# A change to a kernel

A Trainium2 kernel in Tile. Each change is traced through the code before it is run; then its result is given, and at the end why.

## The inputs

From the reference program:

~~~python
D_MODEL = 1024
BATCH = 1
SEQ = 512
DEPTH = 1
CHUNK = 64
Q_BLOCK = 128
SB_HEADS = 8
SB_HEAD_DIM = 64
SB_WIDTH = SB_HEADS * SB_HEAD_DIM
HG_HEADS = 4
HG_HEAD_DIM = 128
HG_WIDTH = HG_HEADS * HG_HEAD_DIM
N_BRANCH = 2
D_FF = 4 * D_MODEL
IN_COLS = 3 * SB_WIDTH + 4 * HG_WIDTH + N_BRANCH * D_MODEL
EPS = 1e-6
DEPTH_2 = 2
GRID_W = 64
CTX_LEN = 256
N_MIXERS = 2
N_A = (DEPTH_2 + 1) // 2
N_B = DEPTH_2 // 2
MLA_HEADS = 8
QK_NOPE = 128
QK_ROPE = 64
V_DIM = 128
QK_DIM = QK_NOPE + QK_ROPE
Q_LORA = 384
KV_LORA = 256
ROPE_THETA = 10000.0
GM_CHUNK = 128
GM_GROUPS = 8
GM_HALF = 2 * D_MODEL
GM_GROUP_DIM = GM_HALF // GM_GROUPS
FFN_HIDDEN = 4 * D_MODEL
N_MOD = 6
_drawn_inputs = setup_inputs
def setup_inputs(seed=0):
    out = dict(first_inputs(seed))
    for name, value in second_inputs(seed + 1).items():
        if name != "x":
            out[name + "_2"] = value
    return out
def setup_inputs(seed=0):
    import zlib
    import numpy as np
    out = dict(_drawn_inputs(seed))
    spreads = {}
    factors = {'b_gate': 6.064,
     'lb_logits': 2.766,
     'hg_norm_g': 3.349,
     'ctx_2': 4.913,
     'norm_mix_g_2': 3.259,
     'mla_q_a_norm_2': 8.0,
     'mla_kv_a_norm_2': 8.0,
     'mla_q_norm_2': 8.0,
     'mla_k_norm_2': 8.0,
     'gm_ln_g_2': 5.454,
     'gm_ln_b_2': 24.207,
     'gm_bs_2': 5.698,
     'norm_ffn_g_2': 4.561}
    for name, (base, spread) in spreads.items():
        noise = np.random.default_rng([zlib.crc32(name.encode()), seed]).standard_normal(out[name].shape)
        drawn = base * np.exp(spread * noise) if base else spread * noise
        out[name] = __import__('jax').numpy.asarray(drawn.astype(out[name].dtype))
    for name, factor in factors.items():
        out[name] = (out[name] * factor).astype(out[name].dtype)
    return out
~~~

## The kernel

This version passes the check below. Parts that the changes do not touch are left out, as marked.

~~~python
from contextlib import ExitStack, contextmanager
import numpy as np
import concourse.bass as bass
import concourse.tile as tile
from concourse import mybir
F32 = mybir.dt.float32
F32R = mybir.dt.float32r
BF16 = mybir.dt.bfloat16
U32 = mybir.dt.uint32
I32 = mybir.dt.int32
AF = mybir.ActivationFunctionType
ALU = mybir.AluOpType
AX = mybir.AxisListType
PSUM = bass.MemoryType.PSUM
T = 512
TC = 256
EPS = 1e-6
ORDER = ("S0", "H0", "S1", "S2", "H1", "S3", "H2", "G0", "H3", "G1")
LEVELS = (64, 32, 16, 8, 4, 2, 1)
COLS = (
    ("g1", 8), ("bg", 16), ("lba", 4), ("lbb", 4), ("hgg", 4), ("g2", 8), ("gf", 8),
    ("ab0", 48), ("ab1", 48), ("nm0", 8), ("nm1", 8), ("nf0", 8), ("nf1", 8),
    ("qan", 3), ("kvan", 2), ("qnn", 1), ("qnp", 1), ("knn", 1), ("knp", 1), ("lng", 16), ("lnb", 16),
)
COL = {}
_at = 0
for _n, _w in COLS:
    COL[_n] = _at
    _at += _w
NCOL = _at
class Kernel:
    def __init__(self, ctx, tc, aps, tap=None):
        self.ctx, self.tc, self.nc, self.a = ctx, tc, tc.nc, aps
        self.tap = tap or (lambda *x: None)
    def S(self, n=T, dt=F32, name="t"):
        return self.sp.tile([128, n], dt, tag="s", name=name)
    def F(self, n=T, dt=F32, name="f", tag="f"):
        return self.fp.tile([128, n], dt, tag=tag, name=name, bufs=self.tags.get(tag))
    def P(self, name="ps"):
        return self.pp.tile([128, 512], F32, tag="ps", name=name)
    def O(self, name="po"):
        return self.pp.tile([128, 512], F32, tag="po", name=name)
    def Q(self, name="pq", tag="pq"):
        return self.pq.tile([128, 512], F32, tag=tag, name=name, bufs=self.banks[tag])
    @contextmanager
    def phase(self, name, banks, **tags):
        tc = self.tc
        with tc.tile_pool(name=f"f{name}", bufs=1, reuse_waits="tile") as self.fp, ExitStack() as es:
            self.tags, self.banks = tags, banks
            self.pq = es.enter_context(tc.tile_pool(name=f"q{name}", bufs=1, space=PSUM, reuse_waits="tile"))
            yield
    def col(self, name, i=0):
        c = COL[name] + i
        return self.cols[:, c:c + 1]
    def tt(self, out, a, b, op, eng=None):
        (eng or self.nc.vector).tensor_tensor(out=out, in0=a, in1=b, op=op)
    def stt(self, out, a, s, b, op0, op1, eng=None):
        (eng or self.nc.vector).scalar_tensor_tensor(out=out, in0=a, scalar=s, in1=b, op0=op0, op1=op1)
    def act(self, out, x, func, scale=1.0, bias=0.0, **k):
        self.nc.scalar.activation(out=out, in_=x, func=func, scale=scale, bias=bias, **k)
    def split_into(self, hi, lo, x, gain=None):
        nc = self.nc
        if gain is None:
            nc.scalar.copy(hi, x)
            self.tt(lo, x, hi.bitcast(F32), ALU.subtract)
        else:
            self.act(hi, x, AF.Copy, scale=gain)
            self.stt(lo, x, gain, hi.bitcast(F32), ALU.mult, ALU.subtract)
    def split(self, x, gain=None, n=T, tag=None):
        if tag is None:
            hi, lo = self.S(n, F32R, "hi"), self.S(n, F32R, "lo")
        else:
            hi, lo = self.F(n, F32R, "hi", tag), self.F(n, F32R, "lo", tag)
        self.split_into(hi, lo, x, gain)
        return hi, lo
    def wload(self, src):
        n = src.shape[-1]
        raw = self.wp.tile([128, 1024], F32, tag="wr", name="wr")[:, :n]
        self.last_load = self.nc.sync.dma_start(raw, src)
        hi = self.wp.tile([128, 1024], F32R, tag="wh", name="wh")[:, :n]
        lo = self.wp.tile([128, 1024], F32R, tag="wl", name="wl")[:, :n]
        self.split_into(hi, lo, raw)
        return hi, lo
    def wsplit(self, w, k, c=128):
        hi, lo = w
        return [(hi[:, i * c:(i + 1) * c], lo[:, i * c:(i + 1) * c]) for i in range(k)]
    def mm3(self, out, ls, rs, start=True, stop=True):
        n = len(ls)
        for i, ((lh, ll), (rh, rl)) in enumerate(zip(ls, rs)):
            self.nc.tensor.matmul(out, lh, rh, start=start and i == 0, stop=False)
            self.nc.tensor.matmul(out, lh, rl, start=False, stop=False)
            self.nc.tensor.matmul(out, ll, rh, start=False, stop=stop and i == n - 1)
    def mm(self, out, l, r, start=True, stop=True):
        self.nc.tensor.matmul(out, l, r, start=start, stop=stop)
    def recip(self, out, x):
        self.nc.vector.reciprocal(out=out, in_=x)
    class Sum:
        def __init__(self, k, n=T):
            self.k, self.n, self.acc = k, n, None
        def add(self, x, gain=1.0):
            k = self.k
            sq = k.S(self.n, name="sq")
            k.act(sq, x, AF.Square, scale=gain)
            if self.acc is None:
                self.acc = sq
            else:
                k.tt(self.acc, self.acc, sq, ALU.add)
    def small(self, n=8, dt=F32, name="c"):
        return self.cp.tile([128, 16], dt, tag="c", name=name)[:, :n]
    def sums(self, acc, n=T, bank=None):
        ps = (bank or self.P)()
        for t in range(n // 128):
            self.mm(ps[:, 2 * t:2 * t + 2], acc[:, 128 * t:128 * t + 128], self.ones[:, 0:2])
        return ps[:, :n // 64]
    def rsqrt(self, out, x, d):
        v = self.nc.vector
        a = self.small(16, name="ra")[:, :x.shape[1]]
        b = self.small(16, name="rb")[:, :x.shape[1]]
        v.tensor_scalar(out=a, in0=x, scalar1=1.0 / d, scalar2=EPS, op0=ALU.mult, op1=ALU.add)
        v.tensor_scalar(out=out.bitcast(I32), in0=a.bitcast(I32), scalar1=-0.5, scalar2=1597463007.0, op0=ALU.mult,
                        op1=ALU.add)
        for _ in range(3):
            self.tt(b, out, out, ALU.mult)
            self.stt(b, b, -0.5, a, ALU.mult, ALU.mult)
            self.stt(out, b, 1.5, out, ALU.add, ALU.mult)
    def spread(self, c, n=T, bank=None):
        k = n // 128
        d = self.S(n, name="diag")
        self.tt(d.rearrange("p (k c) -> p k c", c=128), self.ident[:, None, :].to_broadcast([128, k, 128]),
                c.rearrange("p (k two) -> p k two", two=2)[:, :, 0:1].to_broadcast([128, k, 128]), ALU.mult)
        ps = (bank or self.P)()
        self.mm(ps[:, :n], self.ones, d)
        return ps[:, :n]
    def rstd(self, acc, d, n=T, bank=None):
        c = self.small()[:, :n // 64]
        self.rsqrt(c, self.sums(acc, n, bank), d)
        return self.spread(c, n, bank)
    def mod_gain(self, norm, m, which):
        o = self.kp.tile([128, 8], F32, tag=f"mg{self.uid}", name="mg")
        self.uid += 1
        sc = m[:, 8 * which:8 * which + 8]
        c = COL[norm]
        self.stt(o, sc, 1.0, self.cols[:, c:c + 8], ALU.add, ALU.mult)
        return o
    def modulated(self, xs, r, gains, shifts, n=T, tags=None):
        out = []
        for k in range(8):
            t = self.S(n, name="mod")
            self.stt(t, xs[k], gains[:, k:k + 1], r, ALU.mult, ALU.mult)
            hi, lo = ((self.S(n, F32R, "hl") if tags is None else self.F(n, F32R, "hl", tags[(2 * k + i) % len(tags)]))
                      for i in range(2))
            self.act(hi, t, AF.Identity, bias=shifts[:, k:k + 1])
            self.stt(lo, t, shifts[:, k:k + 1], hi.bitcast(F32), ALU.add, ALU.subtract)
            out.append((hi, lo))
        return out
    def ada_begin(self):
        nc, a = self.nc, self.a
        self.sc = []
        for i in range(2):
            t = self.F(1024, F32, "silu", "silu")
            nc.sync.dma_start(t, a["cc"][i:i + 1, :].to_broadcast([128, 1024]))
            for j in range(2):
                v = t[:, j * 512:(j + 1) * 512]
                s = self.S(name="sg")
                self.act(s, v, AF.Sigmoid)
                self.tt(v, v, s, ALU.mult)
            self.sc.append(t)
    def ada(self, layer, lo, hi):
        nc = self.nc
        for n in range(lo, hi):
            w = self.wp.tile([128, 1024], F32, tag="wr", name="ada")
            nc.sync.dma_start(w, self.a["ada"][layer, n])
            outs = [(self.m[layer], self.sc[0])]
            if layer == 0 and n < 16:
                outs.append((self.m[2], self.sc[1]))
            for m, s in outs:
                d = self.F(1024, BF16, "adaj", "adaj")
                nc.vector.scalar_tensor_tensor(out=d, in0=w, scalar=1.0, in1=s, op0=ALU.mult, op1=ALU.mult,
                                               accum_out=m[:, n:n + 1])
        c = COL[f"ab{layer}"]
        for m in ([self.m[0]] if layer == 0 else [self.m[1]]):
            self.tt(m[:, lo:hi], m[:, lo:hi], self.cols[:, c + lo:c + hi], ALU.add)
        if layer == 0 and lo < 16:
            h = min(hi, 16)
            self.tt(self.m[2][:, lo:h], self.m[2][:, lo:h], self.cols[:, c + lo:c + h], ALU.add)
    def mlp(self, w1, w2, xs, add, scale=None, extra=None, final=None):
        step = [0]
        def ff1(g):
            r = []
            for j in range(8):
                w = self.wload(w1[g * 8 + j])
                ps = self.O() if j % 2 else self.P()
                self.mm3(ps, self.wsplit(w, 8), xs)
                t = self.F(name="relu", tag="relu")
                if scale is None:
                    self.nc.vector.tensor_scalar(out=t, in0=ps, scalar1=0.0, scalar2=None, op0=ALU.max)
                else:
                    self.stt(t, ps, 0.0, scale(), ALU.max, ALU.mult)
                self.act(t, t, AF.Square)
                r.append(self.split(t, tag="f"))
                if extra:
                    extra(step[0])
                    step[0] += 1
            return r
        def ff2(g, acts):
            for m in range(8):
                w = self.wload(w2[g * 8 + m])
                ps = self.Q()
                self.mm3(ps, self.wsplit(w, 8), acts)
                add(m, ps, g == 3)
                if extra:
                    extra(step[0])
                    step[0] += 1
        acts = ff1(0)
        for g in range(4):
            nx = ff1(g + 1) if g < 3 else None
            ff2(g, acts)
            acts = nx
    def run(self):
        nc, tc, ctx, a = self.nc, self.tc, self.ctx, self.a
        self.uid = 0
        self.kp = kp = ctx.enter_context(tc.tile_pool(name="const", bufs=1))
        self.wp = ctx.enter_context(tc.tile_pool(name="w", bufs=3))
        self.sp = ctx.enter_context(tc.tile_pool(name="s", bufs=30))
        self.cp = ctx.enter_context(tc.tile_pool(name="c", bufs=12))
        self.dp = ctx.enter_context(tc.tile_pool(name="d", bufs=1, space=bass.MemoryType.DRAM))
        self.pp = ctx.enter_context(tc.tile_pool(name="ps", bufs=2, space=PSUM))
        self.cols = kp.tile([128, NCOL], F32, tag="cols", name="cols")
        nc.sync.dma_start(self.cols, a["cols"])
        self.ones = kp.tile([128, 128], F32, tag="ones", name="ones")
        nc.vector.memset(self.ones, 1.0)
        self.eps = kp.tile([128, 1], F32, tag="eps", name="eps")
        nc.vector.memset(self.eps, EPS)
        self.ident = kp.tile([128, 128], F32, tag="ident", name="ident")
        nc.sync.dma_start(self.ident, a["ident"])
        self.m = m0, m1, mc = [kp.tile([128, 48], F32, tag=f"m{i}", name="m") for i in range(3)]
        with self.phase("a", dict(wT=3, o=1), xs=16, qv=8, sb=7, hg=16, hm=3, gate=4, lb=1):
            self.mixer_one()
        with self.phase("b", dict(pq=4), f=34, relu=3, silu=2, adaj=2):
            self.mlp_one()
        with self.phase("c", dict(pl=2, pc=1, o=1), cs=2, ckv0=4, ckv1=4, v=16, qz=4, qn=5, k0=8, k1=6, kp0=4, kp1=2, pt=4,
                        pr=4, sm=4, rq=2):
            self.mla(m0, mc)
        with self.phase("d", dict(pq=4), f=34, relu=3, silu=2, adaj=2):
            self.mla_out(m0)
            self.tap("x2", self.x)
            self.modulated_mlp(0, m0)
        self.tap("x3", self.x)
        with self.phase("e", dict(pq=4), f=38, big=3, st=4, mv=4, rv=4, b=2):
            self.gmlp(m1)
        self.tap("x4", self.x)
        with self.phase("f", dict(pq=4), f=40, relu=4):
            self.modulated_mlp(1, m1)
    def mlp_one(self):
        nc, a, h = self.nc, self.a, self.x
        xs = [self.split(h[m], self.col("g2", m)) for m in range(8)]
        self.tap("h", h)
        ssq, r2 = self.ss, []
        def scale():
            if not r2:
                r = self.S(name="rstd")
                nc.scalar.copy(r, self.rstd(ssq.acc, 1024))
                r2.append(r)
            return r2[0]
        self.ada_begin()
        s1, s2 = self.Sum(self), self.Sum(self)
        def add(m, ps, last):
            self.tt(h[m], h[m], ps, ALU.add)
            if last:
                s1.add(h[m])
                s2.add(h[m], self.col("gf", m))
        def extra(i):
            if 4 <= i < 52:
                self.ada(0, i - 4, i - 3)
        self.mlp(a["ff1"], a["ff2"], xs, add, scale, extra)
        self.tap("h2", h)
        c1, c2 = self.small(), self.small()
        p2 = self.sums(s2.acc)
        self.rsqrt(c1, self.sums(s1.acc), 1024)
        self.tt(c2, c1, p2, ALU.mult)
        self.tt(c2, c2, c1, ALU.mult)
        c3 = self.small()
        self.rsqrt(c3, c2, 1024)
        self.tt(c3, c3, c1, ALU.mult)
        self.h, self.c1, self.c2 = h, c1, c3
    def mixer_one(self):
        nc, tc, a = self.nc, self.tc, self.a
        xs, ssq = [], self.Sum(self)
        for k in range(8):
            x = self.S(name="x")
            nc.sync.dma_start(x, a["xT"][k])
            xs.append(self.split(x, self.col("g1", k), tag="xs"))
            ssq.add(x)
        state = {}
        def norm():
            if not state:
                state["r"] = self.S(name="rstd")
                nc.scalar.copy(state["r"], self.rstd(ssq.acc, 1024))
            return state["r"]
        def feat(m, name="u", tag="f"):
            w = self.wload(a["w_in"][m])
            ps = self.P()
            self.mm3(ps, self.wsplit(w, 8), xs)
            t = self.F(name=name, tag=tag)
            self.tt(t, ps, norm(), ALU.mult)
            return t
        qz = [self.F(T, F32R, "qz", "qv") for _ in range(4)]
        vz = [self.F(T, F32R, "vz", "qv") for _ in range(4)]
        for i in range(4):
            nc.gpsimd.memset((qz[i][64:128] if i < 2 else qz[i][0:64]).bitcast(F32), 0.0)
            o = 64 if i < 2 else 0
            nc.gpsimd.memset(vz[i].rearrange("p (t c) -> p t c", c=128)[:, :, o:o + 64].bitcast(F32), 0.0)
        osb, ohg, part, merged = [], [], [], []
        self.hgrn_begin()
        def gated(b, m, o, w, tag):
            t = feat(28 + 8 * b + m, "gate", tag)
            self.act(t, t, AF.Sigmoid, bias=self.col("bg", 8 * b + m))
            ps = self.Q("pg", "wT")
            self.mm3(ps, self.wsplit(self.wload(a[w][m]), 4), o)
            self.tt(t, t, ps, ALU.mult)
            return t
# ... lines 322 to 338 left out
        self.x, self.ss = [], self.Sum(self)
# ... lines 340 to 408 left out
        small = self.F(16, name="small", tag="lb")
# ... lines 410 to 421 left out
    def hgrn(self, h, f, iv, q, g):
# ... lines 423 to 430 left out
        self.act(k, f, AF.Sigmoid, scale=-1.0)
# ... lines 432 to 441 left out
        f2 = self.S(name="f2")
# ... lines 443 to 474 left out
        for l in range(8):
            ps = self.O("sc")
            if l < 7:
                w = LEVELS[l]
                x = self.F(name="x", tag="hg")
                B = lambda y: y.rearrange("p (c t) -> p c t", t=2 * w)
                ref = B(b)[:, :, w - 1:w].to_broadcast([128, T // (2 * w), w])
                self.tt(B(x)[:, :, 0:w], ref, B(b)[:, :, 0:w], ALU.subtract, nc.gpsimd)
                self.tt(B(x)[:, :, w:], B(b)[:, :, w:], ref, ALU.subtract, nc.gpsimd)
                self.act(x, x, AF.Exp)
                self.tt(B(x)[:, :, 0:w], B(x)[:, :, 0:w], B(k)[:, :, 0:w], ALU.mult)
                self.tt(B(x)[:, :, w:], B(x)[:, :, w:], B(q)[:, :, w:], ALU.mult)
                ls = rs = x
            else:
                ls, rs = k, q
            for j in range(4):
                c = slice(128 * j, 128 * j + 128)
                self.mm(ps[:, c], ls[:, c], rs[:, c])
            nc.vector.copy_predicated(C3(sT), masks[l], C3(ps))
        o = self.O("o")
        for j in range(4):
            c = slice(128 * j, 128 * j + 128)
            self.mm(o[:, c], v[j], sT[:, c], stop=j == 0)
            if j:
                self.mm(o[:, c], st[:, 128 * j - 128:128 * j], qe[:, c], start=False)
        self.tap(f"ohr{h}", [o])
        ss = self.Sum(self)
        ss.add(o)
        oo = self.S(name="oo")
        self.act(oo, o, AF.Copy, scale=self.col("hgg", h))
        self.tt(oo, oo, self.rstd(ss.acc, 128, bank=self.O), ALU.mult)
        self.tt(oo, oo, g, ALU.mult)
        self.tap(f"ohg{h}", [oo])
        return oo
    def residual(self, m, ps, gate):
        self.stt(self.x[m], ps, gate, self.x[m], ALU.mult, ALU.add)
    def modulated_mlp(self, layer, m):
        nc, a = self.nc, self.a
        r = self.rstd(self.ss.acc, 1024)
        xs = self.modulated(self.x, r, self.mod_gain(f"nf{layer}", m, 4), m[:, 24:32])
        self.ss = self.Sum(self)
        if layer == 0:
            self.ada_begin()
        def add(i, ps, last):
            self.residual(i, ps, m[:, 40 + i:41 + i])
            if last:
                if layer == 0:
                    self.ss.add(self.x[i])
                else:
                    nc.sync.dma_start(a["out"][i], self.x[i])
        def extra(i):
            if layer == 0 and 4 <= i < 52:
                self.ada(1, i - 4, i - 3)
        self.mlp(a["f1"][layer], a["f2"][layer], xs, add, None, extra)
    def mla(self, m, mc):
        nc, a = self.nc, self.a
        gs = self.mod_gain("nm0", m, 1)
        gh = self.kp.tile([128, 8], F32, tag="gh", name="gh")
        self.tt(gh, gs, self.cols[:, COL["gf"]:COL["gf"] + 8], ALU.mult)
        r = self.spread(self.c2)
        xs = self.modulated(self.h, r, gh, m[:, 0:8], tags=["pt"] * 4 + ["k0"] * 8 + ["kp0"] * 4)
        r = self.spread(self.c1)
        self.saved = self.dp.tile([8, 128, T], F32, tag="saved", name="saved")
        for k in range(8):
            self.stt(self.h[k], self.h[k], self.col("gf", k), r, ALU.mult, ALU.mult)
            nc.sync.dma_start(self.saved[k], self.h[k])
        self.tap("y1", self.h)
# ... lines 542 to 545 left out
        sel = self.kp.tile([128, 8], F32, tag="sel", name="sel")
        nc.sync.dma_start(sel, a["sel"])
        swap = [(i + 16) % 32 for i in range(32)]
        def rope(x):
            s = self.S(name="rot")
            nc.vector.stream_shuffle(s, x, swap)
            self.tt(s, s, sin, ALU.mult, nc.gpsimd)
            self.tt(x, x, cos, ALU.mult)
            self.tt(x, x, s, ALU.add)
        cq, ss = [], self.Sum(self)
        for i in range(3):
            w = self.wload(a["wq_a"][i])
            ps = self.P()
            self.mm3(ps, self.wsplit(w, 8), xs)
            ss.add(ps)
            cq.append(self.split(ps, self.col("qan", i)))
        rcq = self.kp.tile([128, 8], F32, tag="rcq", name="rcq")
        self.rsqrt(rcq, self.sums(ss.acc), 384)
        rb = rcq.rearrange("p (t two) -> p t two", two=2)[:, :, 0:1].to_broadcast([128, 4, 2])
        NS = (T, TC)
        def keys(xs, z):
            n = NS[z]
            raw, ss = [], self.Sum(self, n)
            for i in range(2):
                w = self.wload(a["wkv_a"][i])
                ps = self.P()
                self.mm3(ps[:, :n], self.wsplit(w, 8), xs)
                ss.add(ps[:, :n])
                t = self.S(n, name="ckv")
                self.act(t, ps[:, :n], AF.Copy, scale=self.col("kvan", i))
                raw.append(t)
            w = self.wload(a["wkv_a"][2])
            ps = self.P()
            self.mm3(ps[:, :n], self.wsplit(w, 8), xs)
            pe, pe2 = self.F(n, name="pe", tag=f"pe{z}"), self.F(n, name="pe2", tag=f"pz{z}")
            self.act(pe2, ps[:, :n], AF.Square)
            self.act(pe, ps[:, :n], AF.Copy, scale=self.col("knp"))
            r = self.rstd(ss.acc, 256, n)
            c = []
            for i in range(2):
                self.tt(raw[i], raw[i], r, ALU.mult)
                c.append(self.split(raw[i], n=n, tag=f"ckv{z}"))
            if z == 0:
# ... lines 589 to 605 left out
        H = lambda x: x.rearrange("p (h c) -> p h c", h=2)
        def prepare(p):
# ... lines 608 to 635 left out
            I = self.ident[:, None, :]
# ... lines 637 to 706 left out
        def attend(vs, kn, kpe, qn, q4, rq):
            for h in range(2):
                o = self.Q("o", "o")
                for half in range(2):
# ... lines 711 to 738 left out
                    for j in range(0, 6, 2):
                        ps = self.O(name="pT")
                        for b in range(2):
                            for i in range(2):
                                at = 256 * b + 128 * i
                                nc.tensor.transpose(ps[:, at:at + 128],
                                                    probs[i][:, 128 * (j + b):128 * (j + b) + 128], self.ident)
                        pt = self.split(ps, tag="pt")
                        c = slice(128 * h, 128 * h + 128)
                        for b in range(2):
                            v = vs[j + b]
                            self.mm3(o[:, 256 * half:256 * half + 256], [(v[0][:, c], v[1][:, c])],
                                     [(H(pt[0])[:, b], H(pt[1])[:, b])], start=j + b == 0, stop=j + b == 5)
                self.tap(f"om{len(self.o)}", [o])
                r = self.S(name="o")
                nc.scalar.copy(r, o)
                self.o.append(r)
        now = prepare(0)
        for p in range(4):
            nxt = prepare(p + 1) if p < 3 else None
            attend(*now)
            now = nxt
    def mla_out(self, m):
        nc = self.nc
        o = [self.split(x, tag="f") for x in self.o]
        self.ss, self.x = self.Sum(self), []
        for i in range(8):
            w = self.wload(self.a["wo"][i])
            ps = self.P()
            self.mm3(ps, self.wsplit(w, 8), o)
            x = self.S(name="x")
            nc.sync.dma_start(x, self.saved[i])
            self.x.append(x)
            self.residual(i, ps, m[:, 16 + i:17 + i])
            self.ss.add(x)
    def gmlp(self, m):
        nc, a = self.nc, self.a
        r = self.rstd(self.ss.acc, 1024)
        xs = self.modulated(self.x, r, self.mod_gain("nm1", m, 1), m[:, 0:8])
        ws = self.F(1024, name="ws", tag="big")
        nc.sync.dma_start(ws, a["gws"])
        bs = self.F(1024, name="bs", tag="big")
        nc.sync.dma_start(bs, a["gbs"].to_broadcast([128, 1024]))
        rs = self.F(1024, name="rs", tag="big")
        for i in range(2):
            ps = self.P()
            self.mm(ps, self.ones, ws[:, 512 * i:512 * i + 512])
            nc.scalar.copy(rs[:, 512 * i:512 * i + 512], ps)
        v = [[None] * 4 for _ in range(4)]
        st = [self.F(24, name="st", tag="st") for t in range(4)]
        for n in range(4):
            ps = [self.Q() for _ in range(4)]
            for kp in range(4):
                hi, lo = self.wload(a["gw_v"][n, kp])
                for t in range(4):
                    for i in range(2):
                        xh, xl = xs[2 * kp + i]
                        c = slice(128 * t, 128 * t + 128)
                        self.mm3(ps[t], [(xh[:, c], xl[:, c])],
                                 [(hi[:, 512 * i:512 * i + 512], lo[:, 512 * i:512 * i + 512])],
                                 start=kp == 0 and i == 0, stop=kp == 3 and i == 1)
            for t in range(4):
                v[t][n] = self.F(name="v")
                self.act(v[t][n], ps[t], AF.Gelu)
                nc.vector.bn_stats(out=st[t][:, 6 * n:6 * n + 6], in_=v[t][n])
        for t in range(4):
            mv = self.F(2, name="mv", tag="mv")
            nc.vector.bn_aggr(out=mv, in_=st[t])
            s = self.F(2, name="rv", tag="rv")
            self.rsqrt(s[:, 0:1], mv[:, 1:2], 1)
            for n in range(4):
                nc.vector.tensor_scalar(out=v[t][n], in0=v[t][n], scalar1=mv[:, 0:1], scalar2=s[:, 0:1],
                                        op0=ALU.subtract, op1=ALU.mult)
        um = []
        for c in range(16):
            w = self.wload(a["gw_u"][c])
            ps = self.P()
            self.mm3(ps, self.wsplit(w, 8), xs)
            u = self.S(name="gu")
            self.act(u, ps, AF.Gelu)
            g = c // 2
            gs = slice(128 * g, 128 * g + 128)
            pm = self.Q()
            for t in range(4):
                self.mm(pm[:, 128 * t:128 * t + 128], v[t][c // 4][:, 128 * (c % 4):128 * (c % 4) + 128], ws[:, gs])
            b = self.F(128, name="b", tag="b")
            self.stt(b, rs[:, gs], self.col("lnb", c), bs[:, gs], ALU.mult, ALU.add)
            t = self.S(name="mx")
            t3, p3 = (y.rearrange("p (n q) -> p n q", q=128) for y in (t, pm))
            self.stt(t3, p3, self.col("lng", c), b[:, None, :].to_broadcast([128, 4, 128]), ALU.mult, ALU.add)
            self.tt(u, u, t, ALU.mult)
            self.tap(f"um{c}", [u])
            um.append(self.split(u, tag="f"))
        self.ss = self.Sum(self)
        for i in range(8):
            ps = self.P()
            for g in range(2):
                w = self.wload(a["gw_o"][i, g])
                self.mm3(ps, self.wsplit(w, 8), um[8 * g:8 * g + 8], start=g == 0, stop=g == 1)
            self.residual(i, ps, m[:, 16 + i:17 + i])
            self.ss.add(self.x[i])
def _stat(w):
    k, m = w.shape
    return w.reshape(k // 128, 128, m // 128, 128).transpose(2, 1, 0, 3).reshape(m // 128, 128, k)
def _mov(w):
    k, n = w.shape
    return w.reshape(k // 256, 2, 128, n // 512, 512).transpose(3, 0, 2, 1, 4).reshape(n // 512, k // 256, 128, 1024)
def _down(w):
    return w.reshape(4, 8, 128, 8, 128).transpose(0, 3, 2, 1, 4).reshape(32, 128, 1024)
def _rope():
    half = 32
    inv = (np.float32(10000.0) ** (-np.arange(0, half, 2, dtype=np.float32) / np.float32(half))).astype(np.float32)
    row = np.repeat(np.arange(T // 64, dtype=np.float32), 64)
    col = np.tile(np.arange(64, dtype=np.float32), T // 64)
    ar, ac = row[:, None] * inv, col[:, None] * inv
    ang = np.concatenate([ar, ar, ac, ac], axis=1)
    sign = np.where((np.arange(64) // 16) % 2 == 0, -1.0, 1.0).astype(np.float32)
    return np.tile(np.cos(ang).T, (2, 1)), np.tile((np.sin(ang) * sign).T, (2, 1))
def layout(i):
    d = {}
    d["xT"] = i["x"][0].T.reshape(8, 128, T)
    d["ctxT"] = i["ctx_2"][0].T.reshape(8, 128, TC)
    d["w_in"] = _stat(i["w_in"][0])
    d["w_osb"], d["w_ohg"], d["w_out"] = (_stat(i[n][0]) for n in ("w_o_sb", "w_o_hg", "w_out"))
    d["ff1"], d["ff2"] = _stat(i["w_ff1"][0]), _down(i["w_ff2"][0])
    d["cc"] = np.stack([i["c_2"][0], i["c_ctx_2"]])
    d["ada"] = i["ada_w_2"].transpose(0, 2, 1).reshape(2, 48, 128, 1024)
# ... lines 866 to 886 left out
    vec = dict(g1=i["norm1_g"][0], bg=i["b_gate"][0], lba=lb[0], lbb=lb[1], hgg=i["hg_norm_g"][0],
# ... lines 888 to 890 left out
               qnn=qn[:128], qnp=np.tile(qn[128:], 2), knn=kn[:128], knp=np.tile(kn[128:], 2),
# ... lines 892 to 895 left out
    lo = np.arange(128) < 64
# ... lines 897 to 902 left out
def kernel(**inputs):
# ... lines 904 to 907 left out
    aps = {n[3:]: nc.dram_tensor(n, x.shape, mybir.dt.from_np(x.dtype), kind="ExternalInput").ap()
           for n, x in arrays.items()}
    aps["out"] = nc.dram_tensor("out_T", (8, 128, T), F32, kind="ExternalOutput").ap()
# ... lines 911 to 916 left out
~~~

## The check

Each version is built for the chip and then run in the instruction-level simulator with its race detector on. The run must end, and the outputs must be finite and agree with the reference within bounds. A version can fail by a data race, a semaphore race, a deadlock, NaN or inf, wrong values, a read of memory that it has not written, or a refusal by the build. The simulator fills memory that was never written with NaN and refuses most reads of bytes that still belong to an earlier tile. Tile gives a tile its slot at its first write; tiles of one tag take their slots in the order in which the code first writes them, while other ready work may be reordered; a deadlock over slots is found when the kernel is built.

## Change 1, to the kernel above

~~~diff
--- before.py
+++ after.py
@@ -16,6 +16,7 @@
 TC = 256
 EPS = 1e-6
 ORDER = ("S0", "H0", "S1", "S2", "H1", "S3", "H2", "G0", "H3", "G1")
+HALF = (slice(0, TC), slice(TC, T))
 LEVELS = (64, 32, 16, 8, 4, 2, 1)
 COLS = (
     ("g1", 8), ("bg", 16), ("lba", 4), ("lbb", 4), ("hgg", 4), ("g2", 8), ("gf", 8),
@@ -28,6 +29,8 @@
     COL[_n] = _at
     _at += _w
 NCOL = _at
+def cut(rs, c):
+    return [(h[:, c], l[:, c]) for h, l in rs]
 class Kernel:
     def __init__(self, ctx, tc, aps, tap=None):
         self.ctx, self.tc, self.nc, self.a = ctx, tc, tc.nc, aps
@@ -73,14 +76,24 @@
             hi, lo = self.F(n, F32R, "hi", tag), self.F(n, F32R, "lo", tag)
         self.split_into(hi, lo, x, gain)
         return hi, lo
-    def wload(self, src):
+    def wraw(self, src):
         n = src.shape[-1]
         raw = self.wp.tile([128, 1024], F32, tag="wr", name="wr")[:, :n]
         self.last_load = self.nc.sync.dma_start(raw, src)
+        return raw
+    def wload(self, src):
+        n = src.shape[-1]
+        raw = self.wraw(src)
         hi = self.wp.tile([128, 1024], F32R, tag="wh", name="wh")[:, :n]
         lo = self.wp.tile([128, 1024], F32R, tag="wl", name="wl")[:, :n]
         self.split_into(hi, lo, raw)
         return hi, lo
+    def wkeep(self, src):
+        raw, out = self.wraw(src), []
+        for i in range(2):
+            w = self.split(raw[:, 512 * i:512 * i + 512], tag="f")
+            out += self.wsplit(w, 4)
+        return out
     def wsplit(self, w, k, c=128):
         hi, lo = w
         return [(hi[:, i * c:(i + 1) * c], lo[:, i * c:(i + 1) * c]) for i in range(k)]
@@ -97,14 +110,14 @@
     class Sum:
         def __init__(self, k, n=T):
             self.k, self.n, self.acc = k, n, None
-        def add(self, x, gain=1.0):
+        def add(self, x, gain=1.0, c=slice(None)):
             k = self.k
             sq = k.S(self.n, name="sq")
-            k.act(sq, x, AF.Square, scale=gain)
+            k.act(sq[:, c], x[:, c], AF.Square, scale=gain)
             if self.acc is None:
                 self.acc = sq
             else:
-                k.tt(self.acc, self.acc, sq, ALU.add)
+                k.tt(self.acc[:, c], self.acc[:, c], sq[:, c], ALU.add)
     def small(self, n=8, dt=F32, name="c"):
         return self.cp.tile([128, 16], dt, tag="c", name=name)[:, :n]
     def sums(self, acc, n=T, bank=None):
@@ -115,10 +128,12 @@
     def rsqrt(self, out, x, d):
         v = self.nc.vector
         a = self.small(16, name="ra")[:, :x.shape[1]]
-        b = self.small(16, name="rb")[:, :x.shape[1]]
         v.tensor_scalar(out=a, in0=x, scalar1=1.0 / d, scalar2=EPS, op0=ALU.mult, op1=ALU.add)
-        v.tensor_scalar(out=out.bitcast(I32), in0=a.bitcast(I32), scalar1=-0.5, scalar2=1597463007.0, op0=ALU.mult,
-                        op1=ALU.add)
+        self.newton(out, a)
+    def newton(self, out, a):
+        b = self.small(16, name="rb")[:, :a.shape[1]]
+        self.nc.vector.tensor_scalar(out=out.bitcast(I32), in0=a.bitcast(I32), scalar1=-0.5, scalar2=1597463007.0,
+                                     op0=ALU.mult, op1=ALU.add)
         for _ in range(3):
             self.tt(b, out, out, ALU.mult)
             self.stt(b, b, -0.5, a, ALU.mult, ALU.mult)
@@ -142,6 +157,41 @@
         c = COL[norm]
         self.stt(o, sc, 1.0, self.cols[:, c:c + 8], ALU.add, ALU.mult)
         return o
+    def first(self, ps, ws, xs):
+        for c in HALF:
+            for p, w in zip(ps, ws):
+                self.mm3(p[:, c], w, cut(xs, c))
+    def down(self, srcs, rs, bank, add, done, whole=4):
+        for m in range(whole):
+            ps = bank()
+            for i, src in enumerate(srcs[m]):
+                self.mm3(ps, self.wsplit(self.wload(src), 8), rs[8 * i:8 * i + 8], i == 0, i == len(srcs[m]) - 1)
+            add(m, ps, slice(0, T))
+        kept = {}
+        for z, c in enumerate(HALF):
+            for m in range(whole, 8):
+                ps = bank()[:, :TC]
+                for i, src in enumerate(srcs[m]):
+                    if z == 0:
+                        kept[m, i] = self.wkeep(src) if i == 0 else self.wsplit(self.wload(src), 8)
+                    self.mm3(ps, kept[m, i], cut(rs[8 * i:8 * i + 8], c), i == 0, i == len(srcs[m]) - 1)
+                add(m, ps, c)
+            done(z)
+    def renorm(self, norm, m, which, layer=0):
+        self.xs = [(self.S(T, F32R, "hl"), self.S(T, F32R, "hl")) for _ in range(8)]
+        gains, shifts = self.mod_gain(norm, m, which + 1), m[:, 8 * which:8 * which + 8]
+        def done(z):
+            r = self.rstd(self.ss.acc[:, HALF[z]], 1024, TC)
+            self.modulate(self.xs, self.x, r, gains, shifts, HALF[z])
+        return done
+    def modulate(self, out, xs, r, gains, shifts, c):
+        n = c.stop - c.start
+        for k in range(8):
+            t = self.S(n, name="mod")
+            self.stt(t, xs[k][:, c], gains[:, k:k + 1], r, ALU.mult, ALU.mult)
+            hi, lo = (x[:, c] for x in out[k])
+            self.act(hi, t, AF.Identity, bias=shifts[:, k:k + 1])
+            self.stt(lo, t, shifts[:, k:k + 1], hi.bitcast(F32), ALU.add, ALU.subtract)
     def modulated(self, xs, r, gains, shifts, n=T, tags=None):
         out = []
         for k in range(8):
@@ -183,14 +233,25 @@
         if layer == 0 and lo < 16:
             h = min(hi, 16)
             self.tt(self.m[2][:, lo:h], self.m[2][:, lo:h], self.cols[:, c + lo:c + h], ALU.add)
-    def mlp(self, w1, w2, xs, add, scale=None, extra=None, final=None):
+    def mlp(self, w1, w2, xs, add, scale=None, extra=None, done=None):
         step = [0]
+        def tick():
+            if extra:
+                extra(step[0])
+                step[0] += 1
         def ff1(g):
             r = []
             for j in range(8):
-                w = self.wload(w1[g * 8 + j])
-                ps = self.O() if j % 2 else self.P()
-                self.mm3(ps, self.wsplit(w, 8), xs)
+                if g == 0 and done:
+                    if j == 0:
+                        ps3 = [self.P(), self.O(), self.P()]
+                        self.first(ps3, [self.wsplit(self.wload(w1[i]), 8) for i in range(3)], xs)
+                if g == 0 and done and j < 3:
+                    ps = ps3[j]
+                else:
+                    w = self.wload(w1[g * 8 + j])
+                    ps = self.O() if j % 2 else self.P()
+                    self.mm3(ps, self.wsplit(w, 8), xs)
                 t = self.F(name="relu", tag="relu")
                 if scale is None:
                     self.nc.vector.tensor_scalar(out=t, in0=ps, scalar1=0.0, scalar2=None, op0=ALU.max)
@@ -198,19 +259,19 @@
                     self.stt(t, ps, 0.0, scale(), ALU.max, ALU.mult)
                 self.act(t, t, AF.Square)
                 r.append(self.split(t, tag="f"))
-                if extra:
-                    extra(step[0])
-                    step[0] += 1
+                tick()
             return r
         def ff2(g, acts):
+            if g == 3 and done:
+                self.down([[w2[g * 8 + m]] for m in range(8)], acts, self.Q,
+                          lambda m, ps, c: add(m, ps, c, True), done)
+                return
             for m in range(8):
                 w = self.wload(w2[g * 8 + m])
                 ps = self.Q()
                 self.mm3(ps, self.wsplit(w, 8), acts)
-                add(m, ps, g == 3)
-                if extra:
-                    extra(step[0])
-                    step[0] += 1
+                add(m, ps, slice(0, T), g == 3)
+                tick()
         acts = ff1(0)
         for g in range(4):
             nx = ff1(g + 1) if g < 3 else None
@@ -264,25 +325,33 @@
             return r2[0]
         self.ada_begin()
         s1, s2 = self.Sum(self), self.Sum(self)
-        def add(m, ps, last):
-            self.tt(h[m], h[m], ps, ALU.add)
+        m0 = self.m[0]
+        def add(m, ps, c, last):
+            self.tt(h[m][:, c], h[m][:, c], ps, ALU.add)
             if last:
-                s1.add(h[m])
-                s2.add(h[m], self.col("gf", m))
+                s1.add(h[m], c=c)
+                s2.add(h[m], self.col("gf", m), c=c)
         def extra(i):
             if 4 <= i < 52:
                 self.ada(0, i - 4, i - 3)
-        self.mlp(a["ff1"], a["ff2"], xs, add, scale, extra)
+        self.c1 = self.kp.tile([128, 8], F32, tag="c1", name="c1")
+        gs = self.kp.tile([128, 8], F32, tag="gh", name="gh")
+        def done(z):
+            if z == 0:
+                self.xs = [(self.S(T, F32R, "hl"), self.S(T, F32R, "hl")) for _ in range(8)]
+                self.tt(gs, self.mod_gain("nm0", m0, 1), self.cols[:, COL["gf"]:COL["gf"] + 8], ALU.mult)
+            c = HALF[z]
+            a, e = self.small(16), self.small(16)
+            for i, x in enumerate((s1, s2)):
+                self.nc.vector.tensor_scalar(out=a[:, 4 * i:4 * i + 4], in0=self.sums(x.acc[:, c], TC), scalar1=1.0 / 1024,
+                                             scalar2=EPS if i == 0 else None, op0=ALU.mult, **(dict(op1=ALU.add) if i == 0 else {}))
+            self.stt(a[:, 4:8], a[:, 0:4], EPS, a[:, 4:8], ALU.mult, ALU.add)
+            self.newton(e[:, 0:8], a[:, 0:8])
+            self.nc.vector.tensor_copy(out=self.c1[:, 4 * z:4 * z + 4], in_=e[:, 0:4])
+            self.modulate(self.xs, h, self.spread(e[:, 4:8], TC), gs, m0[:, 0:8], c)
+        self.h = h
+        self.mlp(a["ff1"], a["ff2"], xs, add, scale, extra, done)
         self.tap("h2", h)
-        c1, c2 = self.small(), self.small()
-        p2 = self.sums(s2.acc)
-        self.rsqrt(c1, self.sums(s1.acc), 1024)
-        self.tt(c2, c1, p2, ALU.mult)
-        self.tt(c2, c2, c1, ALU.mult)
-        c3 = self.small()
-        self.rsqrt(c3, c2, 1024)
-        self.tt(c3, c3, c1, ALU.mult)
-        self.h, self.c1, self.c2 = h, c1, c3
     def mixer_one(self):
         nc, tc, a = self.nc, self.tc, self.a
         xs, ssq = [], self.Sum(self)
@@ -506,33 +575,33 @@
         self.tt(oo, oo, g, ALU.mult)
         self.tap(f"ohg{h}", [oo])
         return oo
-    def residual(self, m, ps, gate):
-        self.stt(self.x[m], ps, gate, self.x[m], ALU.mult, ALU.add)
+    def residual(self, m, ps, gate, c):
+        self.stt(self.x[m][:, c], ps, gate, self.x[m][:, c], ALU.mult, ALU.add)
     def modulated_mlp(self, layer, m):
         nc, a = self.nc, self.a
-        r = self.rstd(self.ss.acc, 1024)
-        xs = self.modulated(self.x, r, self.mod_gain(f"nf{layer}", m, 4), m[:, 24:32])
+        xs = self.xs
         self.ss = self.Sum(self)
         if layer == 0:
             self.ada_begin()
-        def add(i, ps, last):
-            self.residual(i, ps, m[:, 40 + i:41 + i])
+        def add(i, ps, c, last):
+            self.residual(i, ps, m[:, 40 + i:41 + i], c)
             if last:
                 if layer == 0:
-                    self.ss.add(self.x[i])
+                    self.ss.add(self.x[i], c=c)
                 else:
                     nc.sync.dma_start(a["out"][i], self.x[i])
         def extra(i):
             if layer == 0 and 4 <= i < 52:
                 self.ada(1, i - 4, i - 3)
-        self.mlp(a["f1"][layer], a["f2"][layer], xs, add, None, extra)
+        state = []
+        def done(z):
+            if not state:
+                state.append(self.renorm("nm1", self.m[1], 0))
+            state[0](z)
+        self.mlp(a["f1"][layer], a["f2"][layer], xs, add, None, extra, done if layer == 0 else None)
     def mla(self, m, mc):
         nc, a = self.nc, self.a
-        gs = self.mod_gain("nm0", m, 1)
-        gh = self.kp.tile([128, 8], F32, tag="gh", name="gh")
-        self.tt(gh, gs, self.cols[:, COL["gf"]:COL["gf"] + 8], ALU.mult)
-        r = self.spread(self.c2)
-        xs = self.modulated(self.h, r, gh, m[:, 0:8], tags=["pt"] * 4 + ["k0"] * 8 + ["kp0"] * 4)
+        xs = self.xs
         r = self.spread(self.c1)
         self.saved = self.dp.tile([8, 128, T], F32, tag="saved", name="saved")
         for k in range(8):
@@ -553,10 +622,10 @@
             self.tt(x, x, cos, ALU.mult)
             self.tt(x, x, s, ALU.add)
         cq, ss = [], self.Sum(self)
+        pq = [self.P(), self.O(), self.P()]
+        self.first(pq, [self.wsplit(self.wload(a["wq_a"][i]), 8) for i in range(3)], xs)
         for i in range(3):
-            w = self.wload(a["wq_a"][i])
-            ps = self.P()
-            self.mm3(ps, self.wsplit(w, 8), xs)
+            ps = pq[i]
             ss.add(ps)
             cq.append(self.split(ps, self.col("qan", i)))
         rcq = self.kp.tile([128, 8], F32, tag="rcq", name="rcq")
@@ -763,18 +832,16 @@
         o = [self.split(x, tag="f") for x in self.o]
         self.ss, self.x = self.Sum(self), []
         for i in range(8):
-            w = self.wload(self.a["wo"][i])
-            ps = self.P()
-            self.mm3(ps, self.wsplit(w, 8), o)
             x = self.S(name="x")
             nc.sync.dma_start(x, self.saved[i])
             self.x.append(x)
-            self.residual(i, ps, m[:, 16 + i:17 + i])
-            self.ss.add(x)
+        def add(i, ps, c):
+            self.residual(i, ps, m[:, 16 + i:17 + i], c)
+            self.ss.add(self.x[i], c=c)
+        self.down([[self.a["wo"][i]] for i in range(8)], o, self.P, add, self.renorm("nf0", m, 3))
     def gmlp(self, m):
         nc, a = self.nc, self.a
-        r = self.rstd(self.ss.acc, 1024)
-        xs = self.modulated(self.x, r, self.mod_gain("nm1", m, 1), m[:, 0:8])
+        xs = self.xs
         ws = self.F(1024, name="ws", tag="big")
         nc.sync.dma_start(ws, a["gws"])
         bs = self.F(1024, name="bs", tag="big")
@@ -788,9 +855,13 @@
         st = [self.F(24, name="st", tag="st") for t in range(4)]
         for n in range(4):
             ps = [self.Q() for _ in range(4)]
-            for kp in range(4):
-                hi, lo = self.wload(a["gw_v"][n, kp])
-                for t in range(4):
+            wv = {}
+            for kp, ts in (((0, (0, 1)), (1, (0, 1)), (2, (0, 1)), (0, (2, 3)), (1, (2, 3)), (2, (2, 3)), (3, range(4))) if n == 0
+                           else [(kp, range(4)) for kp in range(4)]):
+                if kp not in wv:
+                    wv[kp] = self.wload(a["gw_v"][n, kp])
+                hi, lo = wv[kp]
+                for t in ts:
                     for i in range(2):
                         xh, xl = xs[2 * kp + i]
                         c = slice(128 * t, 128 * t + 128)
@@ -830,13 +901,10 @@
             self.tap(f"um{c}", [u])
             um.append(self.split(u, tag="f"))
         self.ss = self.Sum(self)
-        for i in range(8):
-            ps = self.P()
-            for g in range(2):
-                w = self.wload(a["gw_o"][i, g])
-                self.mm3(ps, self.wsplit(w, 8), um[8 * g:8 * g + 8], start=g == 0, stop=g == 1)
-            self.residual(i, ps, m[:, 16 + i:17 + i])
-            self.ss.add(self.x[i])
+        def add(i, ps, c):
+            self.residual(i, ps, m[:, 16 + i:17 + i], c)
+            self.ss.add(self.x[i], c=c)
+        self.down([[a["gw_o"][i, g] for g in range(2)] for i in range(8)], um, self.P, add, self.renorm("nf1", m, 3), 7)
 def _stat(w):
     k, m = w.shape
     return w.reshape(k // 128, 128, m // 128, 128).transpose(2, 1, 0, 3).reshape(m // 128, 128, k)
~~~

### Trace

**1. Hunks in order.**
- `HALF`, `cut`: column halves 0:256 and 256:512, and slicing of (hi, lo) pairs.
- `wraw`/`wload`/`wkeep`: `wkeep` puts four 512-wide tiles per weight under tag "f".
- `Sum.add` gains a column slice `c`.
- `rsqrt` is split, giving `newton`.
- `first`: several PSUM tiles filled by halves.
- `down`: `whole` full rows, then halves with kept weights.
- `renorm`, `modulate`: sixteen "s" tiles filled by halves.
- `mlp`: the first three `ff1` rows go through `first` into `[self.P(), self.O(), self.P()]`; the last `ff2` goes through `down`.
- `mlp_one`: new `done`, with `c1` and `gh` in the constant pool.
- `residual`, `modulated_mlp`: column slice, `xs` from `self.xs`.
- `mla`: `xs` now in "s"; three `wq_a` rows through `first`.
- `mla_out`, `gmlp`: `down`, and a reordered n = 0 weight loop.

**2. Does restarting a group in the second half of a bank spoil the first half?** `first` runs all of `mm3(p[:, c], w, cut(xs, c))` for 0:256 on every tile before 256:512. The second `start` clears has_written bits over the whole bank and keeps the data, as the Trainium skill's PSUM page says. Columns 0:256 already have their stop matmul by then and are never added to again. Sums are intact.

**3. Weight slots in `first`.** Three `wload` calls precede the matmuls and take 3 slots each of "wr", "wh", "wl", where `bufs=3`. The fourth load follows the matmuls that free the first. In `gmlp` n = 0, kp = 3 is loaded only after kp 0 has served t = 2, 3. Both fit.

**4. "f" slots in `down`.** Phase b: 16 for `acts` of g = 3, and 4 rows × 4 tiles = 16 from `wkeep`: 32 of 34. Phase d in `mla_out`: 16 for `o` plus 16: 32 of 34. Phase e: `um` 32 plus one kept row of 4: 36 of 38. The second kept weight of m = 7 holds one "wh" and one "wl" slot, and no load follows it inside `down`. These counts hold.

**5. Partial sums.** Is any half of `acc` unwritten? `whole` is 4 or 7, so m = 0 calls `add(m, ps, slice(0, T))` and `self.acc = sq` is written in full. Later halves touch only `sq[:, c]`. Both halves are written before `done(z)` reads them.

**6. Arithmetic of `done` in `mlp_one`.** `a[:, 0:4]` is s1/1024 + EPS and `a[:, 4:8]` is s2/1024; the `stt` gives EPS·a1 + s2/1024. The old c1·rsqrt(c1²·s2/1024 + EPS) equals the inverse root of that. `spread(e[:, 4:8], TC)` wants 4 columns and gets 4. `c1` fills columns 0:4 then 4:8. The values agree.

**7. Are the modulation vectors ready?** Ticks before `ff2(3)`: four `ff1` and three `ff2`, 56 in all; `extra` needs steps 4 to 51. `m0` and `m1` are complete before `done(0)`.

**8. PSUM slots of tag "ps" in `ff1(0)` of `mlp_one`.** The pool is `tc.tile_pool(name="ps", bufs=2, space=PSUM)`, so "ps" has two slots and "po" two. At j = 0:
`ps3 = [self.P(), self.O(), self.P()]`
`self.first(ps3, ...)`
The first trip with c = 0:256 writes ps3[0] (ps slot A), ps3[1] (a po slot), ps3[2] (ps slot B). Both "ps" slots now belong to unread tiles.

Then `ps = ps3[j]`, and since `mlp_one` passes `scale`:
`self.stt(t, ps, 0.0, scale(), ALU.max, ALU.mult)`

Who else asks for "ps" before this `stt` is emitted? `scale()` finds `r2` empty and runs `nc.scalar.copy(r, self.rstd(ssq.acc, 1024))`. `rstd` is called with no `bank`, so `sums` does `ps = (bank or self.P)()` and writes it by `self.mm(ps[:, 2 * t:2 * t + 2], ...)`. This is a third "ps" tile, and `spread` makes a fourth.

**9. Can slot A or B come free for the third tile?** The only reader of ps3[0] is the `stt` at j = 0, whose in1 is `r`. The chain for `r` is the `sums` matmul, `rsqrt`, the `spread` matmul, `scalar.copy`. The `sums` matmul waits for a slot. ps3[2] is read by the `stt` at j = 2, which also takes `scale()`, the same `r`. So neither slot is released before `r` exists, and `r` needs a released slot.

Could reordering put the `sums` tile first? Tiles of one tag are first written in code order, and `first` is emitted before `scale()`. Could `r2` have been filled earlier? `scale` is defined in `mlp_one`, passed only to `mlp`, and first called at this line; `ada_begin` and `extra` do not call it. Could the free "po" slot serve? `bank` is `None` here, so `self.P` is taken.

Before the change, j = 0 held a single `ps`. `sums` took the second slot, `rsqrt` read it and freed it, and `spread` reused it. The old order had one slot to spare; the new one has none. The cycle closes.

**10. The other users of `first`.** Layer 0 of `modulated_mlp` passes `scale` as `None`, so each relu reads only its PSUM tile and frees it. In `mla`, `r = self.spread(self.c1)` holds one "ps" slot until eight `stt` on `h` have read it; these do not depend on `pq`, so `pq[2]` gets its slot. `sums(ss.acc)` follows the three reads of `pq`. No cycle in either.

**11. "s" slots.** In phase b at `done(0)`: `h` 8, two `acc`, sixteen new `xs`, making 26 of 30; the old `xs` and `r2` ended at `ff1(3)`. In `mla`, `xs` 16 and `cq` 6 leave 8 for the printed part of `keys`. The context lines are left out, so no verdict is drawn there.

**12. Weighing.** Steps 8 and 9 give a cycle on every schedule: the `sums` matmul waits for a "ps" slot, and both slots wait for `stt` instructions that need its result. It rests only on printed lines (`ssq` comes from the partly left-out `mixer_one`, but its origin does not alter the slot count). It is met in phase b, when slots are assigned. No earlier fault was found among the changed lines. The forecast is a deadlock over the PSUM slots of "ps", found when the kernel is built.

Verdict before the run: it deadlocks (chance of passing: 3 in 100).

### Result

The version deadlocked.

~~~text
DeadlockException: Deadlock detected!
Tile ps_4195 (needed by I-4196, InstMatmult from kernel.py::107) is waiting for a slot of tag 'ps' (without tag= or offset=, a tile's tag is its name) of pool 'ps' (bufs=2); all of that tag's slots are held by ps_4027, ps_4029.
Tile po_4328 (needed by I-4329, InstMatmult from kernel.py::103) is waiting for a slot of tag 'po' (without tag= or offset=, a tile's tag is its name) of pool 'ps' (bufs=2); all of that tag's slots are held by po_4028, po_4244.
Tile wh_4416 (needed by I-4418, InstTensorCopy from kernel.py::67) is waiting for a slot of tag 'wh' (without tag= or offset=, a tile's tag is its name) of pool 'w' (bufs=3); all of that tag's slots are held by wh_4278, wh_4324, wh_4370.
Tile ada_4544 (needed by I-4545, InstDMACopy from kernel.py::222) is waiting for a slot of tag 'wr' of pool 'w' (bufs=3); all of that tag's slots are held by wr_4414, wr_4460, wr_4506.
If the tiles on a line above must be live at the same time, raise bufs= for their tag or give some of them another tag.
  line 979, in kernel: with tile.TileContext(nc, schedule_with_timeline_sim=True) as tc, ExitStack() as ctx:
~~~

## Trying a fix

Steps 8 and 9 found it: ps_4027 and ps_4029 are `ps3[0]` and `ps3[2]`; ps_4195 is the tile of `sums`. The other three waiting tiles queue behind. `rstd` inside `scale()` must take its banks from the idle "pq" tag, which leaves `first` untouched.

~~~diff
--- before.py
+++ after.py
@@ -321,5 +321,5 @@
             if not r2:
                 r = self.S(name="rstd")
-                nc.scalar.copy(r, self.rstd(ssq.acc, 1024))
+                nc.scalar.copy(r, self.rstd(ssq.acc, 1024, bank=self.Q))
                 r2.append(r)
             return r2[0]
~~~

Phase b has four "pq" slots, first needed by `ff2(0)`. `sums` and `spread` take two and release them after `rsqrt` and the copy, so `r` no longer needs a "ps" slot. No PSUM is added and the values stay the same. The remaining risk is a fault hidden behind this one, chiefly the "s" slots in `mla`, where left-out lines follow the 16 tiles of `xs` and 6 of `cq`. Chance of passing: 84 in 100.

The patched version passed the check.

The run confirms that the two banks of `rstd` in `mlp_one` can come from "pq", and that the other waiting tiles cleared with them; the patched version was not run on a chip. The patch cures the fault for the check: `first` stays in all three uses and nothing else of the change is taken back. Calling `scale()` before `self.first(ps3, ...)` would be another place to mend, untested here.

## Why change 1 failed

The deciding rule, stated under the check, is that tiles of one tag are first written in code order. A tile first written after the holders of every slot therefore needs one of them released, so the readers of at least one holder must not depend on that later tile; here the readers of both do. The cycle thus does not depend on the schedule.

On a chip. The build stops while the instructions are being ordered, so no program exists and nothing reaches a chip.

The trace in hindsight. Steps 8 and 9 decided it, and the message bears them out. Recounted: 56 ticks before `ff2(3)`, 32 of 34 and 36 of 38 "f" slots, all as stated. The pass of the patched version bears out step 10 on `first` in layer 0 and in `mla`, steps 4 and 5 on `down`, and step 3 on weight slots, for the build and the simulator only. Step 11's 8 "s" tiles of `h` rest on left-out lines of `mixer_one`, and its `keys` count was left open; the same pass shows the slots suffice.

To carry over. When a change holds several tiles of one tag, in PSUM or SBUF, before their first readers, check whether anything that those readers need is built through a further tile of the same tag that is first written later, and count that tile against `bufs`.
